# A change to a kernel

A Trainium2 kernel in Tile. Each change is traced through the code before it is run; then its result is given, and at the end why.

## The inputs

From the reference program:

~~~python
D_MODEL = 1024
BATCH = 1
SEQ = 256
DEPTH = 1
GMLP_WIDTH = D_MODEL
GMLP_GROUPS = 4
GMLP_CHUNK = 128
N_HEADS = 8
HEAD_DIM = D_MODEL // N_HEADS
ATTN_WIDTH = N_HEADS * HEAD_DIM
MOBA_BLOCK = 256
MOBA_TOPK = 3
MOBA_QCHUNK = 16
N_EXPERTS = 32
TOP_K = 4
D_EXPERT = D_MODEL
SWIGLU_LIMIT = 7.0
SWIGLU_ALPHA = 1.702
MOE_BLOCK = 256
LN_EPS = 1e-5
DEEPNORM_ALPHA = (2 * DEPTH) ** 0.25
DEEPNORM_BETA = (8 * DEPTH) ** -0.25
IN_SPLITS = (GMLP_WIDTH, GMLP_WIDTH, ATTN_WIDTH, ATTN_WIDTH, ATTN_WIDTH, D_MODEL, D_MODEL)
IN_COLS = sum(IN_SPLITS)
kernel_name = "hybrid_gmlp_moba_moe_deepnorm"
_drawn_inputs = setup_inputs
def setup_inputs(seed: int = 0) -> dict:
    key = jax.random.key(seed)
    ks = jax.random.split(key, 24)
    f32 = jnp.float32
    def nrm(k, shape, scale):
        return jax.random.normal(k, shape, f32) * scale
    D, L, E, F = D_MODEL, DEPTH, N_EXPERTS, D_EXPERT
    C, G = GMLP_CHUNK, GMLP_GROUPS
    return {
        "x": nrm(ks[0], (BATCH, SEQ, D), 1.0),
        "ln_in_g": 1.0 + nrm(ks[1], (D,), 0.02),
        "ln_in_b": nrm(ks[2], (D,), 0.02),
        "w_in": nrm(ks[3], (L, D, IN_COLS), D ** -0.5),
        "gmlp_ln_g": 1.0 + nrm(ks[4], (L, GMLP_WIDTH), 0.02),
        "gmlp_ln_b": nrm(ks[5], (L, GMLP_WIDTH), 0.02),
        "w_spatial": nrm(ks[6], (L, G, C, C), C ** -0.5),
        "b_spatial": 1.0 + nrm(ks[7], (L, G, C), 0.02),
        "w_branch_a": nrm(ks[8], (L, GMLP_WIDTH, D), GMLP_WIDTH ** -0.5),
        "w_branch_b": nrm(ks[9], (L, ATTN_WIDTH, D), ATTN_WIDTH ** -0.5),
        "w_out": nrm(ks[10], (L, D, D), DEEPNORM_BETA * D ** -0.5),
        "ln_mix_g": 1.0 + nrm(ks[11], (L, D), 0.02),
        "ln_mix_b": nrm(ks[12], (L, D), 0.02),
        "w_router": nrm(ks[13], (L, D, E), D ** -0.5),
        "b_router": nrm(ks[14], (L, E), 0.01),
        "w_up": nrm(ks[15], (L, E, D, 2 * F), D ** -0.5),
        "b_up": nrm(ks[16], (L, E, 2 * F), 0.01),
        "w_down": nrm(ks[17], (L, E, F, D), DEEPNORM_BETA * F ** -0.5),
        "b_down": nrm(ks[18], (L, E, D), 0.01),
        "ln_ffn_g": 1.0 + nrm(ks[19], (L, D), 0.02),
        "ln_ffn_b": nrm(ks[20], (L, D), 0.02),
    }
def setup_inputs(seed=0):
    import zlib
    import numpy as np
    out = dict(_drawn_inputs(seed))
    spreads = {}
    factors = {'gmlp_ln_g': 74.075,
     'gmlp_ln_b': 79.767,
     'b_spatial': 58.538,
     'b_router': 3.477,
     'b_up': 8.0,
     'b_down': 8.0,
     'ln_ffn_g': 23.04,
     'ln_ffn_b': 23.807}
    for name, (base, spread) in spreads.items():
        noise = np.random.default_rng([zlib.crc32(name.encode()), seed]).standard_normal(out[name].shape)
        drawn = base * np.exp(spread * noise) if base else spread * noise
        out[name] = __import__('jax').numpy.asarray(drawn.astype(out[name].dtype))
    for name, factor in factors.items():
        out[name] = (out[name] * factor).astype(out[name].dtype)
    return out
~~~

## The kernel

This version passes the check below. Parts that the changes do not touch are left out, as marked.

~~~python
from contextlib import ExitStack
import concourse.bass as bass
import concourse.tile as tile
from concourse import mybir
from concourse._compat import with_exitstack
FT = mybir.dt.float32
FR = mybir.dt.float32r
BF = mybir.dt.bfloat16
I32 = mybir.dt.int32
U32 = mybir.dt.uint32
AF = mybir.ActivationFunctionType
OP = mybir.AluOpType
AX = mybir.AxisListType
PSUM = bass.MemoryType.PSUM
P = 128
D = 1024
T = 2
NC = 8
H = 8
HD = 128
G = 4
NE = 32
TOPK = 4
CAP = 32
WHOLE = range(5, 30)
LEFT_AT, RESIDUAL_AT, NORM_AT = 5, (7, 12), 17
W0, W1, W2, W3, W4, W5 = 9, 3, 9, 7, 5, 3
MS = {mybir.EngineType.PE}
STARTS = {mybir.EngineType.PE, mybir.EngineType.DVE, mybir.EngineType.Activation}
STATIC = {0: 0, 3: 1}
SINGLE = (1, 2, 4, 6, 8, 10, 12, 15, 17, 20, 23, 25, 28, 30, 31)
TRIPLE = (9, 16, 24)
N2, N3 = 15, 3
BLOCKS = [1 if p in SINGLE else 3 if p in TRIPLE else 2 for p in range(NE)]
CODES = [100 + STATIC.get(p, 0) for p in range(NE)]
for blocks, lo in ((3, 0), (2, N3), (1, N2)):
    for i, p in enumerate([p for p in range(NE) if p not in STATIC and BLOCKS[p] == blocks]):
        CODES[p] = lo + i
assert sorted(CODES) == list(range(NE - 2)) + [100, 101]
GRP = 4
NOV = 32
NB = NE + NOV
EPS = 1e-5
LIMIT = 7.0
SW_ALPHA = 1.702
ALPHA = 2.0 ** 0.25
@with_exitstack
def tile_kernel(ctx: ExitStack, tc: tile.TileContext, x, ln_in_g, ln_in_b, w_in, gmlp_ln_g, gmlp_ln_b,
# ... lines 49 to 51 left out
    keep = ctx.enter_context(tc.tile_pool(name="keep", bufs=1))
    ringp = ctx.enter_context(tc.tile_pool(name="ring", bufs=1))
    small = ctx.enter_context(tc.tile_pool(name="small", bufs=2))
    s1 = ExitStack()
    bank = {"pool": s1.enter_context(tc.tile_pool(name="psum1", bufs=1, space=PSUM)), "mm": 4, "tp": 2, "at": 2}
    def ps_mm():
        return bank["pool"].tile([P, 512], FT, name="mm", bufs=bank["mm"])
    def ps_tp():
        return bank["pool"].tile([P, 512], FT, name="tp", bufs=bank["tp"])
    def ps_at():
        return bank["pool"].tile([P, 512], FT, name="at", bufs=bank["at"])
    def bcast(src, n):
        return bass.AP(tensor=src.tensor, offset=src.offset, ap=[[0, P], [1, n]])
    x_t = x[0].rearrange("(t p) d -> p t d", p=P)
    out_t = out[0].rearrange("(t p) d -> p t d", p=P)
    R = [ringp.tile([P, 8192], FT, name=f"R{i}") for i in range(4)]
    xn = keep.tile([P, T, D], FT, name="xn")
    for t in range(T):
        nc.sync.dma_start(xn[:, t], x_t[:, t])
    ident = keep.tile([P, P], FT, name="ident")
# ... lines 72 to 74 left out
    mhalf = keep.tile([P, 1], FT, name="mhalf")
    nc.vector.memset(mhalf, -0.5)
    rows0 = keep.tile([P, P], FR, name="rows0")
    sp1 = s1.enter_context(tc.tile_pool(name="s1", bufs=1))
    ones = keep.tile([P, P], BF, name="ones")
    nc.vector.memset(ones, 1.0)
    lnrow = sp1.tile([2 * NC, P], FT, name="lnrow")
    nc.scalar.dma_start(lnrow[:NC], ln_in_g.rearrange("(c p) -> c p", p=P))
    nc.scalar.dma_start(lnrow[NC:], ln_in_b.rearrange("(c p) -> c p", p=P))
    lm = keep.tile([P, 2, NC], FT, name="lm")
    wr = keep.tile([P, NC, NE], FT, name="wr")
    rb = keep.tile([P, NE], FT, name="rb")
# ... lines 87 to 90 left out
    bup_h = keep.tile([P, 512], FR, name="bup_h")
    bup_l = keep.tile([P, 512], FR, name="bup_l")
    def sub(r, lo, shape):
        n = shape[0] * shape[1] if len(shape) == 2 else shape[0]
        v = R[r][:, lo:lo + n]
        if len(shape) == 2:
            v = v.rearrange("p (a b) -> p a b", a=shape[0])
        return v
# ... lines 99 to 120 left out
    mats = [wi[:, 1024:2048], wi[:, 0:1024], wi[:, 2048:3072], wi[:, 3072:4096], wi[:, 4096:5120],
            wi[:, 5120:6144], w_branch_a[0], wi[:, 6144:7168], w_branch_b[0], w_out[0]]
    names = ["va", "ua", "q", "k", "v", "ga", "A", "gb", "B", "O"]
    n_pieces = 2 * len(mats)
    def load_piece(i):
        src = mats[i // 2][:, (i % 2) * 512:(i % 2) * 512 + 512].rearrange("(c p) n -> p c n", p=P)
        dst = piece_v[i % 3]
        if i == 0:
            for j in range(4):
                nc.sync.dma_start(dst[:, 2 * j:2 * j + 2], src[:, 2 * j:2 * j + 2])
        else:
            nc.sync.dma_start(dst, src)
# ... lines 133 to 135 left out
    for p in range(NE):
        before_it = [("d", p - 1)] if p and p < NE - 1 else []
        steps += before_it + [("a", p)] if BLOCKS[p] > 2 else [("a", p)] + before_it
        steps.append(("b", p))
# ... lines 140 to 146 left out
    def half(slot):
        return R[slot // 2][:, slot % 2 * 4096:slot % 2 * 4096 + 4096]
    done = []
    def load_next(slot):
# ... lines 151 to 158 left out
        done.clear()
        for i, to in enumerate(slots):
            ring[p, k[0] + str(int(k[1]) + i)] = to
        if p not in expert_at:
            expert_at[p] = nc.values_load(dyn["ids"][0:1, p:p + 1], engines=[mybir.EngineType.SP], min_val=0,
                                          max_val=NE - 1)
        e, h = expert_at[p], int(k[1])
        if n == 2:
            assert h == 0 and slots[0] % 2 == 0 and slots[1] == slots[0] + 1
            to = R[slots[0] // 2]
        else:
            to = half(slot)
        if k[0] == "d":
            src = wd[e] if isinstance(e, int) else wd[bass.ds(e, 1)].rearrange("o p h n -> (o p) h n")
            if n == 2:
                to = to.rearrange("p (h n) -> p h n", h=2)
            else:
                src = src[:, h]
# ... lines 177 to 180 left out
        if len(ring) == len(order):
            for j in range(4):
                nc.sync.dma_start(to[:, j * 1024:(j + 1) * 1024], src[:, j * 1024:(j + 1) * 1024])
        else:
            nc.sync.dma_start(to, src)
    for i in range(3):
        load_piece(i)
# ... lines 188 to 194 left out
    mask1 = sp1.tile([P, 256], FT, name="mask1")
# ... lines 196 to 198 left out
    hTh = sp1.tile([P, NC, 256], FR, name="hTh")
    hTl = sp1.tile([P, NC, 256], FR, name="hTl")
    yTh = sp1.tile([P, NC, 256], FR, name="yTh")
    yTl = sp1.tile([P, NC, 256], FR, name="yTl")
    def ln_stats(src):
        st = small.tile([P, 2, 6], FT, name="st")
        for j in range(2):
            nc.vector.bn_stats(st[:, j], src[:, j * 512:(j + 1) * 512])
        mv = small.tile([P, 4], FT, name="mv")
        nc.vector.bn_aggr(mv[:, 0:2], st)
        nc.vector.tensor_scalar(mv[:, 2:3], mv[:, 1:2], EPS, None, op0=OP.add)
        nc.gpsimd.tensor_tensor(mv[:, 3:4], mv[:, 2:3], mhalf, op=OP.pow)
        def finish(dst):
            nc.vector.tensor_scalar(dst, src, mv[:, 0:1], mv[:, 3:4], op0=OP.subtract, op1=OP.mult)
        return finish
    def ln_norm(src, dst):
        ln_stats(src)(dst)
    def split_psum(ps, hi, lo):
        nc.scalar.activation(hi, ps, AF.Copy)
        nc.vector.tensor_tensor(lo, ps, hi.bitcast(FT), op=OP.subtract)
    lnc = sp1.tile([P, 2, NC], FT, name="lnc")
    def warm(n, ps):
        for _ in range(n):
            nc.tensor.matmul(ps.rearrange("p (a q) -> p a q", a=4), ones, ones[:, None, :].to_broadcast([P, 4, P]),
                             start=True, stop=True)
    first_ps = []
    def first_T(j):
        ps = ps_tp() if j < 2 else ps_at()
        for t in range(T):
            for i in range(2):
                c = 2 * j + i
                o = i * 256 + t * P
                nc.tensor.transpose(ps[:, o:o + P], xn[:, t, c * P:(c + 1) * P], ident)
        first_ps.append(ps)
    def first_split(j):
# ... lines 234 to 244 left out
        nc.scalar.activation(h, tmp[:, o:o + 2], AF.Copy)
        nc.vector.tensor_tensor(hTl[:, 2 * j:2 * j + 2], tmp[:, o:o + 2], h.bitcast(FT), op=OP.subtract)
    nc.gpsimd.affine_select(ws_raw, ws_raw, pattern=[[0, G], [-1, P]], compare_op=OP.is_ge, fill=0.0, base=0,
                            channel_multiplier=1)
    bsT = sp1.tile([P, G], FT, name="bsT")
    def constants():
        iota = dict(allow_small_or_imprecise_dtypes=True)
        k = {}
        k["iota_e"] = keep.tile([P, NE], FT, name="iota_e")
        nc.gpsimd.iota(k["iota_e"], pattern=[[1, NE]], base=0, channel_multiplier=0, **iota)
        k["iota_s"] = keep.tile([P, 3 * CAP], FT, name="iota_s")
        nc.gpsimd.iota(k["iota_s"], pattern=[[1, 3 * CAP]], base=1, channel_multiplier=0, **iota)
        k["ones"] = ones
        k["before"] = keep.tile([P, P], BF, name="before")
        nc.gpsimd.affine_select(k["before"], k["ones"], pattern=[[1, P]], compare_op=OP.is_gt, fill=0.0, base=0,
                                channel_multiplier=-1)
        k["iota_p"] = keep.tile([P, 1], FT, name="iota_p")
        nc.gpsimd.iota(k["iota_p"], pattern=[[0, 1]], base=0, channel_multiplier=1, **iota)
        k["rows"] = keep.tile([P, P], FT, name="rows_of")
# ... lines 264 to 266 left out
        k["stack"] = keep.tile([P, NE], FT, name="stack")
# ... lines 268 to 270 left out
        k["onesf"] = keep.tile([2 * NE, P], FT, name="onesf")
        nc.vector.memset(k["onesf"], 1.0)
        k["rev_e"] = keep.tile([NE, NE], FT, name="rev_e")
        nc.gpsimd.iota(k["rev_e"], pattern=[[-1, NE]], base=NE - 1, channel_multiplier=0, **iota)
        k["rev_p"] = keep.tile([NE, 1], FT, name="rev_p")
        nc.gpsimd.iota(k["rev_p"], pattern=[[0, 1]], base=NE - 1, channel_multiplier=-1, **iota)
        k["ranked"] = keep.tile([NE, 1], FT, name="ranked")
        nc.vector.tensor_scalar(k["ranked"], k["iota_p"][:NE], 1.5, None, op0=OP.is_gt)
        k["fixed"] = keep.tile([NE, 1], FT, name="fixed")
        nc.vector.tensor_scalar(k["fixed"], k["iota_p"][:NE], 100.0, None, op0=OP.add)
        nc.vector.scalar_tensor_tensor(k["fixed"], k["iota_p"][:NE], 1.5, k["fixed"], op0=OP.is_lt, op1=OP.mult)
        k["code_of"] = keep.tile([NE, NE], FT, name="code_of")
        for p in range(NE):
            nc.gpsimd.memset(k["code_of"][:, p:p + 1], float(CODES[p]))
        k["slots"] = keep.tile([NE, 8], FT, name="slots")
        nc.gpsimd.iota(k["slots"], pattern=[[CAP, 8]], base=0, channel_multiplier=0, **iota)
        k["number"] = keep.tile([NE, NOV], FT, name="number")
        nc.gpsimd.iota(k["number"], pattern=[[1, NOV]], base=0, channel_multiplier=0, **iota)
        return k
    def router_prep():
        ps = ps_mm()
        for c in range(NC):
            nc.tensor.matmul(ps[:, :NE], lm[:, 1, c:c + 1].to_broadcast([P, P]), wr[:, c], start=c == 0, stop=c == NC - 1)
        return ps
    def router_end(ps):
        nc.vector.tensor_tensor(rb, ps[:, :NE], rb, op=OP.add)
        wrg = wr
        nc.vector.tensor_tensor(wrg, wr, lm[:, 0, :, None].to_broadcast([P, NC, NE]), op=OP.mult)
        return wrg
    def split_bias():
        nc.scalar.activation(bup_h, bup, AF.Copy)
        nc.gpsimd.tensor_tensor(bup_l, bup, bup_h.bitcast(FT), op=OP.subtract)
    def spatial_prep():
        ps = ps_tp()
        for g in range(G):
            nc.tensor.transpose(ps[:, g * P:(g + 1) * P], ws_raw[:, g], ident)
        nc.scalar.activation(wsT, ps.rearrange("p (g s) -> p g s", g=G), AF.Copy)
        ps = ps_tp()
        nc.tensor.transpose(ps[:, :G], bs_raw, ident[:G, :G])
        nc.vector.tensor_copy(bsT, ps[:, :G])
    def to_T(src, dh, dl, halves=(0, 1)):
        for hf in halves:
            for t in range(T):
                ps = ps_tp()
                for i in range(4):
                    c = 4 * hf + i
                    nc.tensor.transpose(ps[:, i * P:(i + 1) * P], src[:, t, c * P:(c + 1) * P], ident)
                v = ps.rearrange("p (c q) -> p c q", c=4)
                split_psum(v, dh[:, 4 * hf:4 * hf + 4, t * P:(t + 1) * P], dl[:, 4 * hf:4 * hf + 4, t * P:(t + 1) * P])
    def gmlp_norm():
        for t in range(T):
            ln_norm(va[:, t], va[:, t])
            nc.gpsimd.tensor_tensor(va[:, t], va[:, t], gmlp_gb[:, 0], op=OP.mult)
            nc.gpsimd.tensor_tensor(va[:, t], va[:, t], gmlp_gb[:, 1], op=OP.add)
    def spatial():
        for t in range(T):
            for hf in range(2):
                ps = ps_at()
                for i in range(2):
                    g = 2 * hf + i
                    nc.tensor.matmul(ps[:, i * 256:(i + 1) * 256], wsT[:, g], va[:, t, g * 256:(g + 1) * 256],
                                     start=True, stop=True)
                for i in range(2):
                    g = 2 * hf + i
# ... lines 335 to 338 left out
    def qk_T(src, dst, hf):
        for j in range(2):
            ps = ps_tp()
            for i in range(2):
                hd = 4 * hf + 2 * j + i
                for t in range(T):
                    o = i * 256 + t * P
                    nc.tensor.transpose(ps[:, o:o + P], src[:, t, hd * HD:(hd + 1) * HD], ident)
            hd = 4 * hf + 2 * j
            nc.scalar.activation(dst[:, hd:hd + 2], ps.rearrange("p (h q) -> p h q", h=2), AF.Copy)
    nmax = sp1.tile([P, 2, H], FT, name="nmax")
    ssum = sp1.tile([P, 2, H], FT, name="ssum")
    srec = sp1.tile([P, 2, H], FT, name="srec")
    SCALE = HD ** -0.5
    def scores():
        for j in range(2):
            ps = ps_at()
            for i in range(4):
                hd = 4 * j + i
                nc.tensor.matmul(ps[:, i * P:(i + 1) * P], qT[:, hd, 0:P], kT[:, hd, 0:P], start=True, stop=True)
            m = mask1[:, None, P:256].to_broadcast([P, 4, P])
            nc.vector.scalar_tensor_tensor(S0[:, 4 * j:4 * j + 4], ps.rearrange("p (h k) -> p h k", h=4), SCALE, m,
                                           op0=OP.mult, op1=OP.add)
        for j in range(4):
            ps = ps_at()
            for i in range(2):
                hd = 2 * j + i
                nc.tensor.matmul(ps[:, i * 256:(i + 1) * 256], qT[:, hd, P:256], kT[:, hd, :], start=True, stop=True)
            m = mask1[:, None, :].to_broadcast([P, 2, 256])
            nc.vector.scalar_tensor_tensor(S1[:, 2 * j:2 * j + 2], ps.rearrange("p (h k) -> p h k", h=2), SCALE, m,
                                           op0=OP.mult, op1=OP.add)
        for t, S in ((0, S0), (1, S1)):
            nc.vector.tensor_reduce(nmax[:, t], S, axis=AX.X, op=OP.max, negate=True)
            for hd in range(H):
                nc.scalar.activation(S[:, hd], S[:, hd], AF.Exp, bias=nmax[:, t, hd:hd + 1],
# ... lines 374 to 377 left out
    def attend():
# ... lines 379 to 390 left out
        for j in range(4):
            ps = ps_at()
            for i in range(2):
                hd = 2 * j + i
                o = i * 256
                nc.tensor.matmul(ps[:, o:o + 256], v_s[:, 0, hd * HD:(hd + 1) * HD], PT0[:, hd], start=True, stop=False)
                nc.tensor.matmul(ps[:, o + P:o + 256], v_s[:, 1, hd * HD:(hd + 1) * HD], PT1[:, hd], start=False,
                                 stop=True)
            split_psum(ps.rearrange("p (h q) -> p h q", h=2), yTh[:, 2 * j:2 * j + 2], yTl[:, 2 * j:2 * j + 2])
    units = [(i, j) for i in range(n_pieces) for j in range(4)]
    wsplit = {}
    def split_hi(u):
        if u >= len(units):
            return
        i, j = units[u]
        w = piece_v[i % 3][:, 2 * j:2 * j + 2]
        hi = sp1.tile([P, 2, 512], FR, name="whi", bufs=4)
        nc.scalar.activation(hi, w, AF.Copy)
        wsplit[u] = (hi, w)
    def split_lo(u):
        if u >= len(units):
            return
        hi, w = wsplit[u]
        lo = sp1.tile([P, 2, 512], FR, name="wlo", bufs=4)
        nc.vector.tensor_tensor(lo, w, hi.bitcast(FT), op=OP.subtract)
        wsplit[u] = (hi, lo)
    def evac(i, ps, ts=range(T)):
        nm, hf = names[i // 2], i % 2
        s = slice(hf * 512, hf * 512 + 512)
        for t in ts:
# ... lines 421 to 431 left out
            elif nm == "ga":
                nc.scalar.activation(G1[:, t, s], p, AF.Sigmoid)
            elif nm == "gb":
                nc.scalar.activation(G2[:, t, s], p, AF.Sigmoid)
            elif nm == "A":
# ... lines 437 to 442 left out
    LOOK = 3
    def product(i, first=None):
        a_h, a_l = {"A": (yTh, yTl), "B": (yTh, yTl)}.get(names[i // 2], (hTh, hTl))
        ps = [ps_mm(), ps_mm()]
        for j in range(4):
# ... lines 448 to 459 left out
            for k, cc, t in todo:
                c = 2 * j + cc
                nc.tensor.matmul(ps[t], (a_l if k == 1 else a_h)[:, c, t * P:(t + 1) * P], (lo if k == 2 else hi)[:, cc],
                                 start=c == 0 and k == 0, stop=c == NC - 1 and k == 2)
        return ps
    with tc.manual_schedule(engines=STARTS):
# ... lines 466 to 482 left out
        def ahead(j):
            if j < 3:
                split_hi(j + 2)
                first_split(j + 1)
                split_lo(j + 2)
            else:
                for u in range(5, 4 + LOOK):
                    split_hi(u)
                    split_lo(u)
# ... lines 492 to 494 left out
    for i in range(n_pieces):
# ... lines 496 to 499 left out
        if i == n_pieces - 2:
            z_st = [small.tile([P, 2, 6], FT, name="st") for _ in range(T)]
            for t in range(T):
                nc.vector.bn_stats(z_st[t][:, 0], acc[:, t, :512])
        if i == 0:
            acc = sp1.tile([P, T, D], FT, name="acc")
# ... lines 506 to 512 left out
        if i + 3 < n_pieces:
            load_piece(i + 3)
        if nm == "va" and hf == 1:
            gmlp_norm()
        if nm == "q":
# ... lines 518 to 520 left out
        if nm == "k":
            qk_T(k_s, kT, hf)
            if hf == 1:
                scores()
        if nm == "A" and hf == 1:
            attend()
            for slot in (4, 5, 6, 7):
# ... lines 528 to 535 left out
    mvs = [small.tile([P, 4], FT, name="mv") for _ in range(T)]
    def z_scale(t):
        nc.vector.tensor_scalar(mvs[t][:, 2:3], mvs[t][:, 1:2], EPS, None, op0=OP.add)
        nc.gpsimd.tensor_tensor(mvs[t][:, 3:4], mvs[t][:, 2:3], mhalf, op=OP.pow)
    evac(n_pieces - 1, ps, [0])
    nc.vector.bn_stats(z_st[0][:, 1], acc[:, 0, 512:])
    evac(n_pieces - 1, ps, [1])
    nc.vector.bn_aggr(mvs[0][:, 0:2], z_st[0])
    nc.vector.bn_stats(z_st[1][:, 1], acc[:, 1, 512:])
    z_scale(0)
    nc.vector.bn_aggr(mvs[1][:, 0:2], z_st[1])
    z_scale(1)
    zn = xn
    for t in range(T):
        nc.vector.tensor_scalar(zn[:, t].rearrange("p (c q) -> p q c", c=NC),
                                acc[:, t].rearrange("p (q c) -> p q c", c=NC), mvs[t][:, 0:1], mvs[t][:, 3:4],
                                op0=OP.subtract, op1=OP.mult)
    s1.close()
    bank.update(pool=ctx.enter_context(tc.tile_pool(name="psum2", bufs=1, space=PSUM, reuse_waits="tile")), mm=2, tp=1,
                at=1)
    def ps_ac():
        return bank["pool"].tile([P, 1024], FT, name="ac", bufs=2)
    sp2 = ctx.enter_context(tc.tile_pool(name="s2", bufs=1, reuse_waits="tile"))
    R.append(sp2.tile([P, 8192], FT, name="R4"))
    load_next(8)
    load_next(9)
    hT2 = sp2.tile([P, NC, 2 * GRP * CAP], FT, name="hT2")
    xT = [hT2.rearrange("p (g a) q -> p g (a q)", g=2)[:, i].rearrange("p (c q) -> p c q", c=NC) for i in range(2)]
    low, up = 0, 64
    tables = sp2.tile([P, D + T * P], FT, name="tables")
# ... lines 566 to 569 left out
    gates = sp2.tile([P, T, NE + 1], FT, name="gates")
    nc.gpsimd.memset(gates[:, :, NE], ALPHA)
    iota_s, iota_p = const["iota_s"], const["iota_p"]
    def one_hot(dst, n, rank):
        nc.vector.tensor_scalar(dst, iota_s[:, :n], rank, None, op0=OP.is_equal)
    def gather(pt, dst, w, js=range(4), turns=False):
        for j in js:
            ps = (ps_at if turns and j % 2 == 0 else ps_tp)()
            for i in range(2):
                c = 2 * j + i
# ... lines 580 to 590 left out
    def weighted(rank, gate, k):
        ptg = sp2.tile([P, T, P], FT, name="ptg", bufs=2)
        for t in range(T):
            nc.vector.tensor_scalar(ptg[:, t].rearrange("p (n s) -> p n s", n=4),
                                    iota_s[:, None, k * CAP:(k + 1) * CAP].to_broadcast([P, 4, CAP]), rank(t), gate(t),
                                    op0=OP.is_equal, op1=OP.mult)
        return ptg
    def spread(ptg):
        ps = ps_tp()
        for t in range(T):
            nc.tensor.transpose(ps[:, t * P:(t + 1) * P], ptg[:, t], ident)
        qt = sp2.tile([P, T, P], FT, name="qt", bufs=4)
        nc.vector.tensor_copy(qt, ps[:, :T * P].rearrange("p (t q) -> p t q", t=T))
        return qt
    def bias_rows(e4):
        at = sp2.tile([P, P], FR, name="rows", bufs=2)
        nc.vector.tensor_scalar(at, const["rows"], e4, None, op0=OP.is_equal)
        return at
    def up_bias(ps, at):
        nc.tensor.matmul(ps, at, bup_h, start=True, stop=False)
        nc.tensor.matmul(ps, at, bup_l, start=False, stop=False)
    def up_quad(ps, w, xs, c):
        for n in range(4):
            o = c % 2 * 2048 + n * 512
            nc.tensor.matmul(ps[n * CAP:(n + 1) * CAP], xs[:, c], w[:, o:o + 512], start=False, stop=c == NC - 1)
    def swiglu(ps):
        act = sp2.tile([2 * CAP, 512], FT, name="act", bufs=3)
        gg = sp2.tile([2 * CAP, 512], FT, name="gg", bufs=2)
        sg = sp2.tile([2 * CAP, 512], FT, name="sg", bufs=1)
        nc.vector.tensor_scalar(gg, ps[:2 * CAP], LIMIT, None, op0=OP.min)
        nc.scalar.activation(sg, gg, AF.Sigmoid, scale=SW_ALPHA)
        nc.vector.tensor_scalar(act, ps[2 * CAP:], LIMIT, -LIMIT, op0=OP.min, op1=OP.max)
        nc.gpsimd.tensor_tensor(gg, gg, sg, op=OP.mult)
        nc.vector.scalar_tensor_tensor(act, act, 1.0, gg, op0=OP.add, op1=OP.mult)
        return act
    def act_T(act):
        ps = ps_tp()
        v = act.rearrange("p (q c) -> p c q", c=4)
        for c in range(4):
            nc.tensor.transpose(ps[:, c * 2 * CAP:(c + 1) * 2 * CAP], v[:, c], ident[:2 * CAP, :2 * CAP])
        at = sp2.tile([P, 4, 2, CAP], FT, name="actT", bufs=4)
        nc.vector.tensor_copy(at, ps[:, :8 * CAP].rearrange("p (c h s) -> p c h s", c=4, h=2))
        return at
    def down_half(py, at, w, h, tick=None):
        for c in range(4):
            for n in range(4):
                o = c * D + n * 256
                nc.tensor.matmul(py[n * CAP:(n + 1) * CAP, :256], at[:, c, h], w[:, o:o + 256],
                                 start=h == 0 and c == 0, stop=h == 1 and c == 3)
            if tick and c % 2:
                tick()
    def y_of(py):
        y = sp2.tile([P, 256], FT, name="y", bufs=3)
        nc.scalar.activation(y, py[:, :256], AF.Copy)
        return y
    def scatter(y, qt, to, start, stop):
        for t in range(T):
            for n in range(4):
                s = slice(n * CAP, (n + 1) * CAP)
                nc.tensor.matmul(to[n // 2][:, n % 2, t * 256:(t + 1) * 256], qt[s, t], y[s],
                                 start=start and t == 0, stop=stop and t == T - 1)
    tab = sp2.tile([P, 2 * T + 1, NB], FT, name="tab")
    ids = sp2.tile([P, NE], I32, name="ids")
    left = sp2.tile([P, 1], I32, name="left")
    e4 = sp2.tile([P, NE], FT, name="e4")
    dyn["ids"] = ids
    cm = sp2.tile([NE, 16], FT, name="cm")
    nb = sp2.tile([NE, 1], BF, name="nb")
    keys = sp2.tile([NE, NE], FT, name="keys")
    perm = sp2.tile([NE, NB], FT, name="perm")
    shift = sp2.tile([NE, NOV], FT, name="shift")
    def place_counts():
        ps = ps_ac()
        for t in range(T):
            nc.tensor.matmul(ps[:NE, :NE], ones[:, :NE], maskb[:, t], start=t == 0, stop=t == T - 1)
        for t in range(T):
            nc.tensor.matmul(ps[:NE, NE:NE + 1], maskb[:, t], ones[:, 0:1], start=t == 0, stop=t == T - 1)
        count, key, code = (cm[:, i:i + 1] for i in range(3))
        nc.vector.tensor_copy(count, ps[:NE, NE:NE + 1])
        nc.vector.scalar_tensor_tensor(keys, ps[:NE, :NE], 64.0, const["rev_e"], op0=OP.mult, op1=OP.add)
        nc.vector.memset(keys[:, 0:2], -1.0)
        nc.vector.tensor_scalar(key, count, 64.0, const["rev_p"], op0=OP.mult, op1=OP.add)
        nc.vector.tensor_scalar(keys, keys, key, None, op0=OP.is_gt)
        nc.vector.tensor_reduce(code, keys, axis=AX.X, op=OP.add)
        nc.vector.tensor_scalar(code, code, const["ranked"], const["fixed"], op0=OP.mult, op1=OP.add)
        nc.vector.tensor_scalar(perm[:, :NE], const["code_of"], code, None, op0=OP.is_equal)
        return ps
    def place_ids(ps):
        at = ps[:, 512:512 + NE]
        nc.tensor.matmul(at, iota_p[:NE].to_broadcast([NE, P]), perm[:, :NE], start=True, stop=True)
        nc.vector.tensor_copy(ids, at)
        nc.vector.tensor_scalar(e4, at, 4.0, None, op0=OP.mult)
    def place_caps():
        count, key, code, cap, over, nl = (cm[:, i:i + 1] for i in range(6))
        nc.vector.tensor_scalar(cap, code, N2 - 0.5, 1.0, op0=OP.is_lt, op1=OP.add)
        nc.vector.scalar_tensor_tensor(cap, code, N3 - 0.5, cap, op0=OP.is_lt, op1=OP.add)
        nc.vector.scalar_tensor_tensor(cap, code, 99.5, cap, op0=OP.is_gt, op1=OP.add)
        nc.vector.tensor_scalar(cap, cap, float(CAP), None, op0=OP.mult)
        nc.vector.tensor_tensor(over, count, cap, op=OP.subtract)
        nc.vector.tensor_scalar(cm[:, 8:16], const["slots"], over, None, op0=OP.is_lt)
        nc.vector.tensor_reduce(nl, cm[:, 8:16], axis=AX.X, op=OP.add)
        nc.vector.tensor_copy(nb, nl)
    def place_left():
        ps = ps_tp()
        nc.tensor.matmul(ps[:NE, 0:1], before[:NE, :NE], nb, start=True, stop=True)
        nc.tensor.matmul(ps[:, 1:2], ones[:NE], nb, start=True, stop=True)
        cap, nl, lo, hi, at = (cm[:, i:i + 1] for i in (3, 5, 6, 7, 4))
        nc.vector.tensor_copy(left, ps[:, 1:2])
        nc.vector.tensor_copy(lo, ps[:NE, 0:1])
        nc.vector.tensor_tensor(hi, lo, nl, op=OP.add)
        num, pl, sh = const["number"], perm[:, NE:], shift
        nc.vector.tensor_scalar(pl, num, hi, None, op0=OP.is_lt)
        nc.vector.scalar_tensor_tensor(pl, num, lo, pl, op0=OP.is_ge, op1=OP.mult)
        nc.vector.scalar_tensor_tensor(at, lo, -float(CAP), cap, op0=OP.mult, op1=OP.add)
        nc.vector.tensor_scalar(sh, num, float(CAP), at, op0=OP.mult, op1=OP.add)
        nc.vector.scalar_tensor_tensor(sh, sh, -1.0, pl, op0=OP.mult, op1=OP.mult)
    def turn_tables():
        ps = ps_tp()
        for t in range(T):
            nc.tensor.transpose(ps[:NE + 1, t * P:(t + 1) * P], gates[:, t], ident)
            nc.tensor.transpose(ps[:NE, (T + t) * P:(T + t + 1) * P], rk[:, t], ident)
        pd = ps_at()
        for t in range(T):
            nc.tensor.matmul(pd[up:up + NE + 1, t * P:(t + 1) * P], gates[:, t], ident, start=True, stop=True)
        nc.scalar.activation(gD, pd[up:up + NE + 1, :T * P].rearrange("p (t q) -> p t q", t=T), AF.Copy)
        nc.scalar.activation(gT, ps[:NE + 1, :T * P].rearrange("p (t q) -> p t q", t=T), AF.Copy)
        nc.scalar.activation(rkT, ps[:NE, T * P:2 * T * P].rearrange("p (t q) -> p t q", t=T), AF.Copy)
    def place_table(lo, n):
        ps = ps_tp()
        cols = perm[:, lo:lo + n]
        for t in range(T):
            nc.tensor.matmul(ps[:, t * n:(t + 1) * n], rkT[:, t], cols, start=True, stop=lo < NE)
            if lo >= NE:
                nc.tensor.matmul(ps[:, t * n:(t + 1) * n], const["onesf"][:NE], shift, start=False, stop=True)
            nc.tensor.matmul(ps[:, (T + t) * n:(T + t + 1) * n], gT[:NE, t], cols, start=True, stop=True)
        nc.tensor.matmul(ps[:, 2 * T * n:(2 * T + 1) * n], iota_p[:NE].to_broadcast([NE, P]), cols, start=True, stop=True)
        nc.vector.tensor_copy(tab[:, :, lo:lo + n], ps[:, :(2 * T + 1) * n].rearrange("p (a b) -> p a b", b=n))
    def first_table():
        place_table(0, NE)
    def left_table():
        place_left()
        place_table(NE, NOV)
    def load_row(at, src):
        nc.sync.dma_start(tables[at:at + 1, :D], src)
    def spread_row(at, j):
        ps = ps_tp()
        nc.tensor.matmul(ps, const["onesf"][at:at + 1], tables[at:at + 1, j * 512:(j + 1) * 512], start=True, stop=True)
        return ps
    def residual(j):
        ps = spread_row(0, j)
        def part(t, todo):
            ys = []
            for i in range(2):
                y = sp2.tile([P, 256], FT, name="y", bufs=3)
                z = zn[:, t].rearrange("p (c q) -> p q c", c=NC)[:, 64 * j + 32 * i:64 * j + 32 * i + 32]
                nc.vector.scalar_tensor_tensor(y.rearrange("p (q c) -> p q c", c=NC), z, ALPHA,
                                               ps[:, i * 256:(i + 1) * 256].rearrange("p (q c) -> p q c", c=NC),
                                               op0=OP.mult, op1=OP.mult)
                ys.append(y)
            def add():
                for i in range(2):
                    n = 2 * j + i
                    to = yacc[j][:, i, t * 256:(t + 1) * 256]
                    nc.tensor.matmul(to, gD[:, t], bd[:, n * 256:(n + 1) * 256], start=False, stop=False)
                    nc.tensor.matmul(to, ident, ys[i], start=False, stop=False)
            later(2, add)
            if todo:
                later(2, lambda: part(todo[0], todo[1:]))
        part(0, [1])
    def last_norm(a, j):
        nc.scalar.activation(gb[:, a, j * 512:(j + 1) * 512], spread_row((32, 0)[a], j), AF.Copy)
    groups = [[0]]
    for p in range(1, NE):
        if p == 1 or sum(BLOCKS[q] for q in groups[-1]) + BLOCKS[p] > GRP:
            groups.append([])
        groups[-1].append(p)
    group_of = {p: g for g, ps in enumerate(groups) for p in ps}
    at_col = {p: CAP * sum(BLOCKS[q] for q in ps if q < p) for ps in groups for p in ps}
    width = [CAP * sum(BLOCKS[q] for q in ps) for ps in groups]
    pts = {}
    def col(p, t, what):
        if p == 0:
            return (rk, gates)[what][:, t, 0:1]
        return tab[:, what * T + t, p:p + 1]
    def masks(g):
        pts[g] = sp2.tile([P, T, GRP * CAP], FT, name="pt", bufs=2)
        for p in groups[g]:
            for t in range(T):
                n = BLOCKS[p] * CAP
                one_hot(pts[g][:, t, at_col[p]:at_col[p] + n], n, col(p, t, 0))
    def gather_group(g, js=range(4)):
        if g not in pts:
            masks(g)
        gather(pts[g], xT[g % 2], width[g], js, g == 0)
    clock = [0]
    pend = []
    def tick():
        clock[0] += 1
        if pend and pend[0][0] <= clock[0]:
            pend.pop(0)[1]()
    def later(wait, f):
        pend.append((clock[0] + wait, f))
    ups, acts, actTs, qts = {}, {}, {}, {}
    def xs_of(u):
        p, k = u
        o = at_col[p] + k * CAP
        return xT[group_of[p] % 2][:, :, o:o + CAP]
    rows = {}
    def start_up(u, other=False):
        p = u[0]
        if p not in rows:
            rows[p] = bias_rows(e4[:, p:p + 1]) if p else rows0
        ups[u] = (ps_at if other else ps_mm)()
        up_bias(ups[u], rows[p])
    def up_part(us, i):
        w = half(ring[us[0][0], ("a0", "a1", "b0", "b1")[i]])
        for u in us:
            for c in (2 * i, 2 * i + 1):
                up_quad(ups[u], w, xs_of(u), c)
                tick()
    def turn(u):
        actTs[u] = act_T(acts.pop(u))
    def end_up(u):
        acts[u] = swiglu(ups.pop(u))
        later(5, lambda: turn(u))
    LAST = (NE - 1, 0)
    def weigh(u):
        p, k = u
        qts[u] = spread(weighted(lambda t: col(p, t, 0), lambda t: col(p, t, 1), k))
    def step(kind, p, free):
# ... lines 821 to 837 left out
        else:
# ... lines 839 to 841 left out
            for u in blocks:
# ... lines 843 to 847 left out
                y = y_of(py)
                later(2, lambda u=u, y=y: scatter(y, qts.pop(u), yacc, u == (0, 0), False))
    maskb = sp2.tile([P, T, NE], BF, name="maskb")
    rk = sp2.tile([P, T, NE], FT, name="rk")
    def turn_z(t, wide):
        halves = [(ps_at if t else ps_tp)(), wide[:, t * 512:(t + 1) * 512]]
        for j in range(2):
            for i in range(4):
                c = 4 * j + i
                nc.tensor.transpose(halves[j][:, i * P:(i + 1) * P], zn[:, t, c * P:(c + 1) * P], ident)
            dst = hT2[:, 4 * j:4 * j + 4, t * P:(t + 1) * P]
            src = halves[j].rearrange("p (c q) -> p c q", c=4)
            if j and t:
                nc.vector.tensor_copy(dst, src)
            else:
                nc.scalar.activation(dst, src, AF.Copy)
    def logits(t, ps):
        for c in range(NC):
            n = c % 4
            nc.tensor.matmul(ps[n * NE:(n + 1) * NE, :P], wrg[:, c], hT2[:, c, t * P:(t + 1) * P], start=c < 4, stop=c >= 4)
        lt = sp2.tile([P, T, P], FT, name="ptg", bufs=2)[:, 0]
        nc.scalar.activation(lt, ps[:, :P], AF.Copy)
        nc.tensor.matmul(ps[:, P:P + NE], lt, const["stack"], start=True, stop=True)
    def pick(t, ps):
        lg = sp2.tile([P, NE], FT, name="lg", bufs=2)
        nc.vector.tensor_tensor(lg, ps[:, P:P + NE], rb, op=OP.add)
        v8 = sp2.tile([P, 8], FT, name="v8", bufs=2)
        nc.vector.max(v8, lg)
        i8 = sp2.tile([P, 8], U32, name="i8", bufs=2)
        nc.vector.max_index(i8, v8, lg)
        i4 = sp2.tile([P, TOPK], FT, name="i4", bufs=2)
        nc.vector.tensor_copy(i4, i8[:, :TOPK])
        eq = sp2.tile([P, NE, TOPK], FT, name="eq", bufs=1)
        nc.vector.tensor_tensor(eq, const["iota_e"][:, :, None].to_broadcast([P, NE, TOPK]),
                                i4[:, None, :].to_broadcast([P, NE, TOPK]), op=OP.is_equal)
        with nc.allow_low_precision(reason="zeros and ones"):
            nc.vector.tensor_reduce(maskb[:, t], eq, axis=AX.X, op=OP.add)
        return lg, v8
    start_up((0, 0))
    spare = ps_ac()
    warm(W2, spare[:, :512])
    for t in range(T):
        turn_z(t, spare)
    both = ps_ac()
    banks = [both[:, t * 512:(t + 1) * 512] for t in range(T)]
    for t in range(T):
        logits(t, banks[t])
    picks = [pick(t, banks[t]) for t in range(T)]
    nc.sync.dma_start(bd[:NE], b_down[0])
    nc.sync.dma_start(bd[NE:], ln_mix_b)
    idle = ps_at()
    warm(W3, idle)
    for t in range(T):
        if t:
            warm(W4, idle)
        ps = banks[t][:, 256:256 + NE]
        nc.tensor.matmul(ps, before, maskb[:, t], start=True, stop=t == 0)
        if t:
            nc.tensor.matmul(ps, ones, maskb[:, 0], start=False, stop=True)
        nc.vector.scalar_tensor_tensor(rk[:, t], ps, 1.0, maskb[:, t], op0=OP.add, op1=OP.mult)
    masks(0)
    counts = place_counts()
    warm(W5, idle)
    gather_group(0, range(2))
    place_ids(counts)
    start_up((0, 1))
    for t in range(T):
        lg, v8 = picks[t]
        nv = sp2.tile([P, 4], FT, name="nv", bufs=2)
        nc.vector.tensor_scalar(nv[:, 0:1], v8[:, 0:1], -1.0, None, op0=OP.mult)
        ex = sp2.tile([P, NE], FT, name="ex", bufs=1)
        nc.scalar.activation(ex, lg, AF.Exp, bias=nv[:, 0:1])
        nc.vector.scalar_tensor_tensor(ex, ex, 1.0, maskb[:, t], op0=OP.mult, op1=OP.mult, accum_out=nv[:, 1:2])
        nc.vector.reciprocal(nv[:, 2:3], nv[:, 1:2])
        nc.vector.tensor_scalar(gates[:, t, :NE], ex, nv[:, 2:3], None, op0=OP.mult)
    first = [(0, 0), (0, 1)]
    for u in first:
        up_part([u], 0)
    gather_group(0, range(2, 4))
    turn_tables()
    up_part(first, 1)
    first_table()
    chain.close()
    yacc = [ps_ac().rearrange("p (n q) -> p n q", n=2) for _ in range(2)]
    j_of = {g: list(range(4)) if g else [] for g in range(len(groups))}
    with tc.manual_schedule(engines=MS):
        def free(p, k):
            load_next(ring[p, k])
        def fetch(g):
            if g < len(groups):
                masks(g)
                for j in range(4):
                    later(1, lambda: gather_group(g, [j_of[g].pop(0)]))
        free(0, "a0")
        free(0, "a1")
        fetch(1)
        for kind, p in steps[1:-1]:
            while kind == "a" and j_of[group_of[p]]:
                pend.pop(0)[1]()
            step(kind, p, free)
            if kind == "b":
                if p == 0:
                    place_caps()
                g = group_of[p]
                if p == groups[g][-1]:
                    fetch(g + 2)
                if p == LEFT_AT:
                    later(1, left_table)
                if p == LEFT_AT + 1:
                    load_row(0, ln_mix_g)
                    load_row(32, ln_ffn_g)
                if p in RESIDUAL_AT:
                    later(1, lambda p=p: residual(RESIDUAL_AT.index(p)))
                if p == NORM_AT:
                    load_row(0, ln_ffn_b)
                if p == NE - 2:
                    gb = R[ring[p, "b0"] // 2][:, :2 * D].rearrange("p (a d) -> p a d", a=2)
                    for a in range(2):
                        for j in range(2):
                            last_norm(a, j)
        while pend:
            pend.pop(0)[1]()
    f_st = sp2.tile([P, T, 4, 6], FT, name="f_st")
    f_mv = sp2.tile([P, T, 4], FT, name="f_mv")
    def half_stats(t, j):
        for n in range(2):
            nc.vector.bn_stats(f_st[:, t, 2 * j + n], yacc[j][:, n, t * 256:(t + 1) * 256])
    def row_stats(t):
        m = f_mv[:, t]
        nc.vector.bn_aggr(m[:, 0:2], f_st[:, t])
        nc.vector.tensor_scalar(m[:, 2:3], m[:, 1:2], EPS, None, op0=OP.add)
        nc.gpsimd.tensor_tensor(m[:, 3:4], m[:, 2:3], mhalf, op=OP.pow)
    def stats():
        for t in range(T):
            for j in range(2):
                half_stats(t, j)
            row_stats(t)
    with tc.manual_schedule(engines=STARTS):
        py = ps_at()
        for h in range(2):
            down_half(py, actTs[LAST], half(ring[LAST[0], f"d{h}"]), h)
        scatter(y_of(py), qts.pop(LAST), yacc, False, True)
        stats()
    n_left = nc.values_load(left[0:1, 0:1], min_val=0, max_val=NOV)
    with tc.For_i(0, n_left) as i:
        cur = sp2.tile([P, 2 * T + 1, 1], FT, name="cur")
        nc.vector.tensor_copy(cur, tab[:, :, bass.ds(i + NE, 1)])
        idx = sp2.tile([P, 1], I32, name="idx")
        nc.vector.tensor_copy(idx, cur[:, 2 * T])
        e = nc.values_load(idx[0:1, 0:1], engines=[mybir.EngineType.SP], min_val=0, max_val=NE - 1)
        up_e = wu[bass.ds(e, 1)].rearrange("o p n -> (o p) n")
        ra, rbb, rd, rt = [R[ring[k] // 2] for k in ((NE - 1, "a0"), (NE - 1, "b0"), (NE - 2, "d0"), (NE - 1, "d0"))]
        nc.sync.dma_start(ra, up_e[:, 0:8192])
        nc.sync.dma_start(rbb, up_e[:, 8192:16384])
        nc.sync.dma_start(rd.rearrange("p (h n) -> p h n", h=2), wd[bass.ds(e, 1)].rearrange("o p h n -> (o p) h n"))
        four = sp2.tile([P, 1], FT, name="four")
        nc.vector.tensor_scalar(four, cur[:, 2 * T], 4.0, None, op0=OP.mult)
        pt = sp2.tile([P, T, GRP * CAP], FT, name="pt", bufs=2)
        for t in range(T):
            one_hot(pt[:, t, :CAP], CAP, cur[:, t])
        xs = xT[(len(groups) - 1) % 2][:, :, :CAP]
        gather(pt, xs, CAP)
        ps = ps_mm()
        up_bias(ps, bias_rows(four))
        for c in range(NC):
            up_quad(ps, (ra if c < 4 else rbb)[:, c // 2 % 2 * 4096:], xs, c)
        at = act_T(swiglu(ps))
        qt = spread(weighted(lambda t: cur[:, t], lambda t: cur[:, T + t], 0))
        py = ps_at()
        for h in range(2):
            down_half(py, at, rd[:, h * 4096:], h)
        y = y_of(py)
        for j in range(2):
            to = [ps_mm(), ps_mm()]
            for i in range(2):
                s = slice((2 * j + i) * CAP, (2 * j + i + 1) * CAP)
                for t in range(T):
                    nc.tensor.matmul(to[i][:, t * 256:(t + 1) * 256], qt[s, t], y[s], start=True, stop=True)
            for i in range(2):
                nc.vector.tensor_copy(rt[:, :512], to[i])
                nc.vector.tensor_tensor(yacc[j][:, i], yacc[j][:, i], rt[:, :512], op=OP.add)
        stats()
    res = half(ring[NE - 1, "a0"]).rearrange("p (t d) -> p t d", t=4)
    with tc.manual_schedule(engines={mybir.EngineType.DVE, mybir.EngineType.Activation}):
        for t in range(T):
            for j in range(2):
                m = f_mv[:, t]
                cols = slice(j * 512, (j + 1) * 512)
                a = res[:, t, cols]
                nc.vector.scalar_tensor_tensor(a.rearrange("p (n q) -> p n q", n=2),
                                               yacc[j][:, :, t * 256:(t + 1) * 256], m[:, 0:1],
                                               gb[:, 0, cols].rearrange("p (n q) -> p n q", n=2), op0=OP.subtract,
                                               op1=OP.mult)
                nc.vector.scalar_tensor_tensor(a, a, m[:, 3:4], gb[:, 1, cols], op0=OP.mult, op1=OP.add)
                nc.sync.dma_start(out_t[:, t, cols], a)
_INS = ['x', 'ln_in_g', 'ln_in_b', 'w_in', 'gmlp_ln_g', 'gmlp_ln_b', 'w_spatial', 'b_spatial', 'w_branch_a',
        'w_branch_b', 'w_out', 'ln_mix_g', 'ln_mix_b', 'w_router', 'b_router', 'w_up', 'b_up', 'w_down', 'b_down',
        'ln_ffn_g', 'ln_ffn_b']
_OUTS = [((1, 256, 1024), 'float32')]
def kernel(**inputs):
    import numpy as _np
    import concourse.bacc as _bacc
    import concourse.tile as _tile
    from concourse import mybir as _mybir
    from concourse.bass_utils import run_bass_kernel_spmd as _run
    nc = _bacc.Bacc("TRN2", target_bir_lowering=False, num_devices=1, dynamic_dma_scratch_size=1024)
    arrays, args = {}, []
    for name in _INS:
        a = _np.ascontiguousarray(inputs[name])
        arrays[f"in_{name}_dram"] = a
        args.append(nc.dram_tensor(f"in_{name}_dram", a.shape, _mybir.dt.from_np(a.dtype), kind="ExternalInput").ap())
    for i, (shape, dtype) in enumerate(_OUTS):
        dt = _mybir.dt.from_np(_np.dtype(dtype))
        args.append(nc.dram_tensor(f"out_{i}_dram", shape, dt, kind="ExternalOutput").ap())
    with _tile.TileContext(nc) as tc:
        tile_kernel(tc, *args)
    r = _run(nc, [arrays], core_ids=[0])
    got = tuple(r.results[0][f"out_{i}_dram"] for i in range(len(_OUTS)))
    return got[0]
~~~

## The check

Each version is built for the chip and then run in the instruction-level simulator with its race detector on. The run must end, and the outputs must be finite and agree with the reference within bounds. A version can fail by a data race, a semaphore race, a deadlock, NaN or inf, wrong values, a read of memory that it has not written, or a refusal by the build. The simulator fills memory that was never written with NaN and refuses most reads of bytes that still belong to an earlier tile. Tile gives a tile its slot at its first write; tiles of one tag take their slots in the order in which the code first writes them, while other ready work may be reordered; a deadlock over slots is found when the kernel is built. The race detector takes semaphore waits and drains, with what follows from them, as order. Queue order serves between TensorE's matmuls and transposes, except in the row-tile case below; on another engine it does not order a compute instruction's write after an earlier compute instruction's read, whatever the distance. It also counts as data races, when nothing orders them, two engines on one PSUM bank and 32-partition quadrant, reads included; two matmuls from different row tiles of one tiling mode into one bank and quadrant; and two Pool instructions in which different Q7 cores both read or both write the same 16 partitions, the cores being counted from each operand's start partition. A wait on an engine's compute instruction covers its earlier compute instructions. Most reads of SBUF or PSUM bytes last written under another tensor's name are refused, padding included.

## Change 1, to the kernel above

~~~diff
--- before.py
+++ after.py
@@ -647,8 +647,8 @@
         for t in range(T):
             for n in range(4):
                 s = slice(n * CAP, (n + 1) * CAP)
-                nc.tensor.matmul(to[n // 2][:, n % 2, t * 256:(t + 1) * 256], qt[s, t], y[s],
-                                 start=start and t == 0, stop=stop and t == T - 1)
+                nc.tensor.matmul(to[n // 2][:, t, n % 2 * 256:(n % 2 + 1) * 256], qt[s, t], y[s],
+                                 start=start and n % 2 == 0, stop=stop and n % 2 == 1)
     tab = sp2.tile([P, 2 * T + 1, NB], FT, name="tab")
     ids = sp2.tile([P, NE], I32, name="ids")
     left = sp2.tile([P, 1], I32, name="left")
@@ -750,7 +750,7 @@
             def add():
                 for i in range(2):
                     n = 2 * j + i
-                    to = yacc[j][:, i, t * 256:(t + 1) * 256]
+                    to = yacc[j][:, t, i * 256:(i + 1) * 256]
                     nc.tensor.matmul(to, gD[:, t], bd[:, n * 256:(n + 1) * 256], start=False, stop=False)
                     nc.tensor.matmul(to, ident, ys[i], start=False, stop=False)
             later(2, add)
@@ -928,7 +928,7 @@
     up_part(first, 1)
     first_table()
     chain.close()
-    yacc = [ps_ac().rearrange("p (n q) -> p n q", n=2) for _ in range(2)]
+    yacc = [ps_ac().rearrange("p (t n) -> p t n", t=T) for _ in range(2)]
     j_of = {g: list(range(4)) if g else [] for g in range(len(groups))}
     with tc.manual_schedule(engines=MS):
         def free(p, k):
@@ -967,11 +967,8 @@
                             last_norm(a, j)
         while pend:
             pend.pop(0)[1]()
-    f_st = sp2.tile([P, T, 4, 6], FT, name="f_st")
+    f_st = sp2.tile([P, T, 2, 6], FT, name="f_st")
     f_mv = sp2.tile([P, T, 4], FT, name="f_mv")
-    def half_stats(t, j):
-        for n in range(2):
-            nc.vector.bn_stats(f_st[:, t, 2 * j + n], yacc[j][:, n, t * 256:(t + 1) * 256])
     def row_stats(t):
         m = f_mv[:, t]
         nc.vector.bn_aggr(m[:, 0:2], f_st[:, t])
@@ -980,15 +977,15 @@
     def stats():
         for t in range(T):
             for j in range(2):
-                half_stats(t, j)
+                nc.vector.bn_stats(f_st[:, t, j], yacc[j][:, t])
             row_stats(t)
+    n_left = nc.values_load(left[0:1, 0:1], min_val=0, max_val=NOV)
     with tc.manual_schedule(engines=STARTS):
         py = ps_at()
         for h in range(2):
             down_half(py, actTs[LAST], half(ring[LAST[0], f"d{h}"]), h)
         scatter(y_of(py), qts.pop(LAST), yacc, False, True)
         stats()
-    n_left = nc.values_load(left[0:1, 0:1], min_val=0, max_val=NOV)
     with tc.For_i(0, n_left) as i:
         cur = sp2.tile([P, 2 * T + 1, 1], FT, name="cur")
         nc.vector.tensor_copy(cur, tab[:, :, bass.ds(i + NE, 1)])
@@ -1022,10 +1019,10 @@
             for i in range(2):
                 s = slice((2 * j + i) * CAP, (2 * j + i + 1) * CAP)
                 for t in range(T):
-                    nc.tensor.matmul(to[i][:, t * 256:(t + 1) * 256], qt[s, t], y[s], start=True, stop=True)
-            for i in range(2):
-                nc.vector.tensor_copy(rt[:, :512], to[i])
-                nc.vector.tensor_tensor(yacc[j][:, i], yacc[j][:, i], rt[:, :512], op=OP.add)
+                    nc.tensor.matmul(to[t][:, i * 256:(i + 1) * 256], qt[s, t], y[s], start=True, stop=True)
+            for t in range(T):
+                nc.vector.tensor_copy(rt[:, :512], to[t])
+                nc.vector.tensor_tensor(yacc[j][:, t], yacc[j][:, t], rt[:, :512], op=OP.add)
         stats()
     res = half(ring[NE - 1, "a0"]).rearrange("p (t d) -> p t d", t=4)
     with tc.manual_schedule(engines={mybir.EngineType.DVE, mybir.EngineType.Activation}):
@@ -1034,9 +1031,7 @@
                 m = f_mv[:, t]
                 cols = slice(j * 512, (j + 1) * 512)
                 a = res[:, t, cols]
-                nc.vector.scalar_tensor_tensor(a.rearrange("p (n q) -> p n q", n=2),
-                                               yacc[j][:, :, t * 256:(t + 1) * 256], m[:, 0:1],
-                                               gb[:, 0, cols].rearrange("p (n q) -> p n q", n=2), op0=OP.subtract,
+                nc.vector.scalar_tensor_tensor(a, yacc[j][:, t], m[:, 0:1], gb[:, 0, cols], op0=OP.subtract,
                                                op1=OP.mult)
                 nc.vector.scalar_tensor_tensor(a, a, m[:, 3:4], gb[:, 1, cols], op0=OP.mult, op1=OP.add)
                 nc.sync.dma_start(out_t[:, t, cols], a)
~~~

### Trace

1. The hunks, in order.
- `scatter`: destination changes from `to[n // 2][:, n % 2, t*256:...]` to `to[n // 2][:, t, n % 2 * 256:...]`; `start` and `stop` now follow `n % 2`. Touches the PSUM banks of both `yacc` tiles (tag `ac`), `qt[s, t]`, `y[s]`.
- `residual.add`: destination becomes `yacc[j][:, t, i*256:...]`.
- `yacc`: view `p (t n)` instead of `p (n q)`; shape stays [128, 2, 512].
- `f_st` shrinks to [P, T, 2, 6]; `half_stats` is removed.
- `stats`: one `bn_stats` over `yacc[j][:, t]`, 512 columns; `values_load` of `left` moves above the last `manual_schedule(engines=STARTS)` block.
- `For_i` body: matmuls go to `to[t][:, i*256:...]` (tag `mm`); copy and add are indexed by t.
- Final norm: reads `yacc[j][:, t]` whole.

2. Layout. `ps_ac` gives [P, 1024] fp32, 4 KiB per partition, two banks. Index 0 of the middle axis is the first bank and index 1 the second. Before: the bank is chosen by n, and the column half by t. After: the bank is chosen by t, and the column half by `n % 2`. Model column n*256+q of token block t sits in `yacc[n // 2][:, t, (n % 2)*256 + q]`, so `yacc[j][:, t]` is columns j*512 to j*512+512 in order. That matches `gb[:, 0, cols]` with `cols = slice(j * 512, (j + 1) * 512)`.

3. Row tiles in `scatter`. `s = slice(n * CAP, (n + 1) * CAP)` with CAP = 32, so `qt[s, t]` and `y[s]` both start at partition 0, 32, 64, 96 for n = 0, 1, 2, 3. The Trainium skill's "TensorE: Matmul & The Clock Gate" states that the row position of a tile follows the start partition of both operands. Each n is thus its own row tile, with K = 32. `qt[s, t]` is [32, 128], so each output covers 128 partitions, all four quadrants. All four matmuls have the same shape and so one tiling mode.

4. Loop by hand, call A, B the banks of `yacc[0]` and C, D those of `yacc[1]`.
Before, t = 0: n=0 row 0 to A[0:256], n=1 row 32 to B[0:256], n=2 row 64 to C[0:256], n=3 row 96 to D[0:256]; t = 1 repeats with columns 256:512. Each bank has one row tile in `scatter`.
After, t = 0: n=0 row 0 to A[0:256], n=1 row 32 to A[256:512], n=2 row 64 to C[0:256], n=3 row 96 to C[256:512]. For t = 1: n=0 row 0 to B[0:256], n=1 row 32 to B[256:512], n=2 row 64 to D[0:256], n=3 row 96 to D[256:512].
Every bank now receives two row tiles in adjacent instructions.

5. Is there a semaphore wait between the n=0 and n=1 matmuls? They are adjacent on TensorE with nothing between them in the loop. Both read the same `y`, written by one `activation` in `y_of`, and the same `qt`, written by one `tensor_copy` in `spread`. The waits on those producers are needed before n=0 and are not waits on n=0's completion. Tile gives two TensorE instructions on one tile queue order only, and the check does not accept queue order across row tiles of one tiling mode in one bank and quadrant. The Trainium skill's "PSUM — Partial Sum Buffer" states that different row tiles may not use one bank at the same time, that software must order them, and that disjoint columns within a bank and quadrant do not avoid a collision. The pair n=0, n=1 into A is therefore a bank conflict, as are the three other pairs. The call `scatter(y, qts.pop(u), yacc, u == (0, 0), False)` in `step` issues it first for block (0, 0), and every later call repeats it, up to `scatter(y_of(py), qts.pop(LAST), yacc, False, True)`. It depends on neither data nor schedule. The rest of `step` is left out; the printed call is enough.

6. Accumulation flags on the first call, `start` true. n=0 at t=0 starts, clearing the written-bits of all of A, and writes 0:256. n=1 has `start=False`, finds the bits of 256:512 clear and overwrites. n=2 starts C, n=3 overwrites its upper half. At t=1, n=0 starts B and n=2 starts D, leaving A and C untouched. Each bank gets exactly one start, on its first write. Later calls find the bits set and add. On the last call `stop` falls on n=1 and n=3, the last matmul into each bank. In issue order the arithmetic is right.

7. `residual.add`. With `n = 2 * j + i`, `bd[:, n*256:...]` and `ys[i]` go to `yacc[j][:, t, i*256:...]`, the address that step 2 gives for block n and token block t. Both matmuls have `start=False` and run at p = 7 and 12, after block (0, 0) has set the bits. The indices agree.

8. Statistics. `bn_stats` on 512 columns is the width `ln_stats` uses, with one PSUM input lying in one bank. `f_st[:, t, j]` is written for j = 0, 1 before `bn_aggr(m[:, 0:2], f_st[:, t])` reads both. The removed `half_stats` carried only VectorE reads of `yacc`; the new reads depend on the same tiles. `f_st` shrinks, so space does not grow.

9. Moved `values_load`. `left` is written by `tensor_copy(left, ps[:, 1:2])` in `place_left`, queued at `p == LEFT_AT` and run at the latest by `while pend`. That precedes the new position, so the read has its writer.

10. The `For_i` body. For j = 0: i=0 is row 0, t=0 to `to[0][0:256]`, t=1 to `to[1][0:256]`; i=1 is row 32, t=0 to `to[0][256:512]`, t=1 to `to[1][256:512]`. Before, `to[i]` held one row tile. Now each `mm` bank takes rows 0 and 32, or 64 and 96 for j = 1, two instructions apart with no wait on the first. This is the conflict of step 5 again, met only if `n_left` exceeds 0. The values hold: each matmul has `start=True, stop=True`, and a start clears bits without clearing data. The add reads one PSUM input, `yacc[j][:, t]`, and `rt` from SBUF.

11. Final norm. `a` and `gb[:, 0, cols]` are [128, 512] SBUF views from partition 0, `yacc[j][:, t]` is the only PSUM input. Shapes agree and the operands are legal for VectorE.

12. Weighing. Indices, flags, shapes and the moved load all close. Two faults remain, both of one kind. The first is the pair of row tiles 0 and 32 writing bank A in the first `scatter`, certain on every schedule and met early in the expert loop. The second is the same pattern in the `For_i` body, later and dependent on the routing. The printed lines show no operand that the build should refuse. The version is expected to build and then stop on a data race, a PSUM bank conflict between matmuls of different row tiles in `scatter`.

Verdict before the run: it fails with a data race (chance of passing: 5 in 100).

### Result

The version failed with a data race.

~~~text
PsumBankConflict: PSUM bank conflict (core 0): PE WRITE(ac_2196) and the earlier PE WRITE(ac_2196) both use PSUM bank 4, partitions 0-31, and nothing orders them: the earlier instruction is PE instruction #1445 and engine PE is only synchronized with PE instructions through #1424. PSUM collision: two Tensor Engine matmuls from different row tiles (stationary operands at SBUF partitions 0 and 32, tiling mode 32x128) write the same PSUM bank quadrant (partitions 0-127 and 0-127) without ordering. The PE array runs different row tiles of one tiling mode concurrently; on trn2 this is NRT error 1004 (PSUM_COLLISION) at 4 or more fp32 columns per matmul and silently wrong sums at 1-2 columns.
Prior Instruction I-2455 :  PE Matmult out=[dt.float32@ac_2196_set:[[1024, 128], [1, 256]]] in=[dt.float32@y_2436_set:[[256, 32], [1, 256]], dt.float32@qt_2365_set:[[256, 32], [1, 128]]] start_tensor_calc=True stop_tensor_calc=False tile_size=(32, 128) tile_position=(0, 0) 
Current Instruction I-2456 :  PE Matmult out=[dt.float32@ac_2196_set+256:[[1024, 128], [1, 256]]] in=[dt.float32@y_2436_set+8192:[[256, 32], [1, 256]], dt.float32@qt_2365_set+8192:[[256, 32], [1, 128]]] start_tensor_calc=False stop_tensor_calc=False tile_size=(32, 128) tile_position=(32, 0) 
~~~

## Trying a fix

Step 5 found this fault: I-2455 and I-2456 are its n=0 and n=1 pair at row tiles 0 and 32 in `ac_2196`; #1445 has order only through #1424. Packing `y` by column half gives each `yacc[j]` one row tile and mends step 10's loop too.

~~~diff
--- before.py
+++ after.py
@@ -590,8 +590,8 @@
                                          scale=lm[:, 0, c:c + 1], bias=lm[:, 1, c:c + 1])
     def weighted(rank, gate, k):
-        ptg = sp2.tile([P, T, P], FT, name="ptg", bufs=2)
-        for t in range(T):
-            nc.vector.tensor_scalar(ptg[:, t].rearrange("p (n s) -> p n s", n=4),
-                                    iota_s[:, None, k * CAP:(k + 1) * CAP].to_broadcast([P, 4, CAP]), rank(t), gate(t),
+        ptg = sp2.tile([P, T, 2 * CAP], FT, name="ptg", bufs=2)
+        for t in range(T):
+            nc.vector.tensor_scalar(ptg[:, t].rearrange("p (n s) -> p n s", n=2),
+                                    iota_s[:, None, k * CAP:(k + 1) * CAP].to_broadcast([P, 2, CAP]), rank(t), gate(t),
                                     op0=OP.is_equal, op1=OP.mult)
         return ptg
@@ -599,7 +599,7 @@
         ps = ps_tp()
         for t in range(T):
-            nc.tensor.transpose(ps[:, t * P:(t + 1) * P], ptg[:, t], ident)
-        qt = sp2.tile([P, T, P], FT, name="qt", bufs=4)
-        nc.vector.tensor_copy(qt, ps[:, :T * P].rearrange("p (t q) -> p t q", t=T))
+            nc.tensor.transpose(ps[:2 * CAP, t * P:(t + 1) * P], ptg[:, t], ident)
+        qt = sp2.tile([2 * CAP, T, P], FT, name="qt", bufs=4)
+        nc.vector.tensor_copy(qt, ps[:2 * CAP, :T * P].rearrange("p (t q) -> p t q", t=T))
         return qt
     def bias_rows(e4):
@@ -635,5 +635,5 @@
         for c in range(4):
             for n in range(4):
-                o = c * D + n * 256
+                o = c * D + (n % 2 * 2 + n // 2) * 256
                 nc.tensor.matmul(py[n * CAP:(n + 1) * CAP, :256], at[:, c, h], w[:, o:o + 256],
                                  start=h == 0 and c == 0, stop=h == 1 and c == 3)
@@ -641,13 +641,13 @@
                 tick()
     def y_of(py):
-        y = sp2.tile([P, 256], FT, name="y", bufs=3)
-        nc.scalar.activation(y, py[:, :256], AF.Copy)
+        y = sp2.tile([P, 512], FT, name="y", bufs=2)
+        for i in range(2):
+            nc.scalar.activation(y[:2 * CAP, i * 256:(i + 1) * 256], py[i * 2 * CAP:(i + 1) * 2 * CAP, :256], AF.Copy)
         return y
     def scatter(y, qt, to, start, stop):
         for t in range(T):
-            for n in range(4):
-                s = slice(n * CAP, (n + 1) * CAP)
-                nc.tensor.matmul(to[n // 2][:, t, n % 2 * 256:(n % 2 + 1) * 256], qt[s, t], y[s],
-                                 start=start and n % 2 == 0, stop=stop and n % 2 == 1)
+            for j in range(2):
+                s = slice(j * CAP, (j + 1) * CAP)
+                nc.tensor.matmul(to[j][:, t], qt[s, t], y[s], start=start, stop=stop)
     tab = sp2.tile([P, 2 * T + 1, NB], FT, name="tab")
     ids = sp2.tile([P, NE], I32, name="ids")
@@ -740,18 +740,12 @@
         ps = spread_row(0, j)
         def part(t, todo):
-            ys = []
-            for i in range(2):
-                y = sp2.tile([P, 256], FT, name="y", bufs=3)
-                z = zn[:, t].rearrange("p (c q) -> p q c", c=NC)[:, 64 * j + 32 * i:64 * j + 32 * i + 32]
-                nc.vector.scalar_tensor_tensor(y.rearrange("p (q c) -> p q c", c=NC), z, ALPHA,
-                                               ps[:, i * 256:(i + 1) * 256].rearrange("p (q c) -> p q c", c=NC),
-                                               op0=OP.mult, op1=OP.mult)
-                ys.append(y)
+            y = sp2.tile([P, 512], FT, name="y", bufs=2)
+            z = zn[:, t].rearrange("p (c q) -> p q c", c=NC)[:, 64 * j:64 * j + 64]
+            nc.vector.scalar_tensor_tensor(y.rearrange("p (q c) -> p q c", c=NC), z, ALPHA,
+                                           ps.rearrange("p (q c) -> p q c", c=NC), op0=OP.mult, op1=OP.mult)
             def add():
-                for i in range(2):
-                    n = 2 * j + i
-                    to = yacc[j][:, t, i * 256:(i + 1) * 256]
-                    nc.tensor.matmul(to, gD[:, t], bd[:, n * 256:(n + 1) * 256], start=False, stop=False)
-                    nc.tensor.matmul(to, ident, ys[i], start=False, stop=False)
+                to = yacc[j][:, t]
+                nc.tensor.matmul(to, gD[:, t], bd[:, j * 512:(j + 1) * 512], start=False, stop=False)
+                nc.tensor.matmul(to, ident, y, start=False, stop=False)
             later(2, add)
             if todo:
@@ -866,5 +860,5 @@
             n = c % 4
             nc.tensor.matmul(ps[n * NE:(n + 1) * NE, :P], wrg[:, c], hT2[:, c, t * P:(t + 1) * P], start=c < 4, stop=c >= 4)
-        lt = sp2.tile([P, T, P], FT, name="ptg", bufs=2)[:, 0]
+        lt = sp2.tile([P, P], FT, name="ptg", bufs=2)
         nc.scalar.activation(lt, ps[:, :P], AF.Copy)
         nc.tensor.matmul(ps[:, P:P + NE], lt, const["stack"], start=True, stop=True)
@@ -1017,8 +1011,7 @@
         for j in range(2):
             to = [ps_mm(), ps_mm()]
-            for i in range(2):
-                s = slice((2 * j + i) * CAP, (2 * j + i + 1) * CAP)
-                for t in range(T):
-                    nc.tensor.matmul(to[t][:, i * 256:(i + 1) * 256], qt[s, t], y[s], start=True, stop=True)
+            s = slice(j * CAP, (j + 1) * CAP)
+            for t in range(T):
+                nc.tensor.matmul(to[t], qt[s, t], y[s], start=True, stop=True)
             for t in range(T):
                 nc.vector.tensor_copy(rt[:, :512], to[t])
~~~

Banks of `yacc[0]` now take scatter writes only from row tile 0, those of `yacc[1]` only from 32; in the loop, reuse of `mm` waits for the copies. Space balances: `y` grows from 3 to 4 KiB per partition and `ptg` falls from 2 to 1. The main risk is a slot deadlock, since `y` has two slots instead of three; the first-in-first-out `pend` should free them in time. Column order and start flags agree. Chance of passing: 77 in 100.

The patched version passed the check.

The run confirms that the packed `y`, the reordered `down_half` and the merged `residual` adds pass together, and that two `y` slots build; the patched version was not run on a chip. The patch cures the fault and keeps the change's layout. It gives up a third `y` slot and two of four row tiles in `scatter`, and adds an activation per block. No hunk was tested alone, and whether the `For_i` body ran is not shown.

## Why change 1 failed

The deciding rule is in the message and in the Trainium skill's "PSUM — Partial Sum Buffer": different row tiles may not use one bank at once, and software must order them. Before the change each bank took `scatter` writes from one row tile, so queue order served. A chip would be harmed too: message and page agree on error 1004 at 4 or more columns, and these matmuls write 256.

The trace in hindsight. Steps 4 and 5 decided it. The `start_tensor_calc=True` on I-2455 settles that the first call, block (0, 0), is where the run stopped; that the race detector reported at all shows that the build accepted the version. Step 5 rested partly on `step`, which is partly left out, and step 7 took the order of `residual` after the first `scatter` partly from the same left-out lines. Step 7 is also inexact in that the adds run at p = 7 and 12: `residual` is only queued after those steps, and `later(2, add)` puts the adds in later ticks. They still come after block (0, 0). The patched version keeps the lines of steps 8, 9 and 11, and its pass bears them out. The scatter flags of step 6 and the adds of step 7 were rewritten, so their first form was never run to the end. The `For_i` conflict of step 10 was not reached in the failing run.

To carry over. When a change moves the outputs of matmuls between PSUM banks and their operands are partition slices, list for each matmul its tiling mode, its operands' start partition, its bank and its quadrants. Different row tiles of one tiling mode on one bank and quadrant need a semaphore wait or a drain between them, or one row tile for both, or separate banks or quadrants, even when their columns are disjoint.
